# A change to a kernel

A Trainium2 kernel in raw Bass. Each change is traced through the code before it is run; then its result is given, and at the end why.

## The inputs

From the reference program:

~~~python
D_MODEL = 1024
BATCH = 1
SEQ = 256
DEPTH = 1
DEC_BATCH = 8
DEC_SEQ = 16
PAST_LEN = 256
CHUNK = 64
META = 16
HEAD_DIM = 64
MIX_WIDTH = D_MODEL
FOX_WIDTH = MIX_WIDTH // 2
FOX_HEADS = FOX_WIDTH // HEAD_DIM
DIFF_WIDTH = MIX_WIDTH - FOX_WIDTH
DIFF_HEADS = DIFF_WIDTH // (2 * HEAD_DIM)
N_IN = 3 * FOX_WIDTH + FOX_HEADS + 3 * DIFF_WIDTH
SPLITS = [int(i) for i in np.cumsum([FOX_WIDTH, FOX_WIDTH, FOX_WIDTH, FOX_HEADS, DIFF_WIDTH, DIFF_WIDTH, DIFF_WIDTH])[:-1]]
ROPE_THETA = 10000.0
Q_BLOCK = 128
N_EXPERTS = 32
TOP_K = 4
D_FF = D_MODEL
SWIGLU_LIMIT = 7.0
SWIGLU_ALPHA = 1.702
MOE_BLOCK = 128
RMS_EPS = 1e-6
FORGET_BIAS_INIT = 3.0
GAIN_NOISE = 0.01
LAMBDA_STD = 0.1
ROUTER_BIAS_STD = 0.01
BIAS_STD = 0.01
kernel_name = 'fox_diff_hybrid_stream_step'
F32 = jnp.float32
_drawn_inputs = setup_inputs
def setup_inputs(seed: int = 0) -> dict:
    key = jax.random.key(seed)
    ks = iter(jax.random.split(key, 32))
    def normal(shape, scale=1.0):
        return scale * jax.random.normal(next(ks), shape, F32)
    def gain(shape):
        return 1.0 + GAIN_NOISE * normal(shape)
    return {
        'x_prompt': normal((BATCH, SEQ, D_MODEL)),
        'x_sample': normal((DEC_BATCH, DEC_SEQ, D_MODEL)),
        'cache_fox_k': normal((DEPTH, DEC_BATCH, PAST_LEN, FOX_HEADS, HEAD_DIM)),
        'cache_fox_v': normal((DEPTH, DEC_BATCH, PAST_LEN, FOX_HEADS, HEAD_DIM)),
        'cache_fox_logf': jax.nn.log_sigmoid(FORGET_BIAS_INIT + normal((DEPTH, DEC_BATCH, PAST_LEN, FOX_HEADS))),
        'cache_diff_k': normal((DEPTH, DEC_BATCH, PAST_LEN, DIFF_HEADS, 2 * HEAD_DIM)),
        'cache_diff_v': normal((DEPTH, DEC_BATCH, PAST_LEN, DIFF_HEADS, 2 * HEAD_DIM)),
        'meta_tokens': normal((META, D_MODEL)),
        'attn_norm': gain((DEPTH, D_MODEL)),
        'w_in': normal((DEPTH, D_MODEL, N_IN), D_MODEL ** -0.5),
        'b_forget': FORGET_BIAS_INIT + normal((DEPTH, FOX_HEADS), 0.1),
        'fox_q_norm': gain((DEPTH, HEAD_DIM)),
        'fox_k_norm': gain((DEPTH, HEAD_DIM)),
        'diff_q_norm': gain((DEPTH, HEAD_DIM)),
        'diff_k_norm': gain((DEPTH, HEAD_DIM)),
        'lambda_q1': normal((DEPTH, HEAD_DIM), LAMBDA_STD),
        'lambda_k1': normal((DEPTH, HEAD_DIM), LAMBDA_STD),
        'lambda_q2': normal((DEPTH, HEAD_DIM), LAMBDA_STD),
        'lambda_k2': normal((DEPTH, HEAD_DIM), LAMBDA_STD),
        'diff_out_norm': gain((DEPTH, 2 * HEAD_DIM)),
        'w_out': normal((DEPTH, MIX_WIDTH, D_MODEL), MIX_WIDTH ** -0.5),
        'ffn_norm': gain((DEPTH, D_MODEL)),
        'w_router': normal((DEPTH, D_MODEL, N_EXPERTS), D_MODEL ** -0.5),
        'b_router': normal((DEPTH, N_EXPERTS), ROUTER_BIAS_STD),
        'w_gate_up': normal((DEPTH, N_EXPERTS, D_MODEL, 2 * D_FF), D_MODEL ** -0.5),
        'b_gate_up': normal((DEPTH, N_EXPERTS, 2 * D_FF), BIAS_STD),
        'w_down': normal((DEPTH, N_EXPERTS, D_FF, D_MODEL), D_FF ** -0.5),
        'b_down': normal((DEPTH, N_EXPERTS, D_MODEL), BIAS_STD),
    }
def setup_inputs(seed=0):
    import zlib
    import numpy as np
    out = dict(_drawn_inputs(seed))
    spreads = {}
    factors = {'fox_q_norm': 8.0,
     'fox_k_norm': 5.135,
     'diff_k_norm': 3.351,
     'b_gate_up': 8.0,
     'b_down': 8.0}
    for name, (base, spread) in spreads.items():
        noise = np.random.default_rng([zlib.crc32(name.encode()), seed]).standard_normal(out[name].shape)
        drawn = base * np.exp(spread * noise) if base else spread * noise
        out[name] = __import__('jax').numpy.asarray(drawn.astype(out[name].dtype))
    for name, factor in factors.items():
        out[name] = (out[name] * factor).astype(out[name].dtype)
    return out
~~~

## The kernel

This version passes the check below. Parts that the changes do not touch are left out, as marked.

~~~python
import concourse.bass as bass
from concourse import mybir
from contextlib import ExitStack
F32 = mybir.dt.float32
I32 = mybir.dt.int32
U32 = mybir.dt.uint32
ACT = mybir.ActivationFunctionType
ALU = mybir.AluOpType
AX = mybir.AxisListType
D = 1024
META, SEQ, BATCH_D, NEW, PAST = 16, 256, 8, 16, 256
HD = 64
# ... lines 13 to 15 left out
P = 128
# ... lines 17 to 21 left out
NTOK = META + SEQ + P
NKEY_P = META + SEQ
NKEY_S = META + PAST + NEW
SLOTS = 64
PAIRS = E // 2
CHUNKS_OVER = 3 * P // SLOTS - 1
PIECES = 12
RING = 8
SLOT_W = 2048
PIECE_W = 4096
# ... lines 32 to 37 left out
def constants():
# ... lines 39 to 47 left out
    before = ((i[:, None] < i[None, :]) * 1.0).astype(np.float32)
# ... lines 49 to 61 left out
    half = HD // 2
# ... lines 63 to 72 left out
def build(nc, io, out):
    ctx = ExitStack()
    with ctx:
        arena_t = ctx.enter_context(nc.sbuf_tensor("arena", [P, 53200], F32))
        arena = arena_t[:, :]
        psum = ctx.enter_context(nc.psum_tensor("psum", [P, 8 * 512], F32))
        banks = [psum[:, 512 * i:512 * (i + 1)] for i in range(8)]
# ... lines 80 to 83 left out
        def at3(off, a, b):
            return at(off, a * b).rearrange("p (a b) -> p a b", a=a)
# ... lines 86 to 89 left out
        base = RING * PIECE_W
        C = {}
# ... lines 92 to 104 left out
        lf_new = at3(take(64), 8, 8)
        lf = at3(take(32), 4, 8)
# ... lines 107 to 110 left out
        stat = at(take(48), 48)
        xeps = stat[:, 36:40]
        nc0 = take(NKEY_P)
        hnT = at3(take(8 * NTOK), 8, NTOK)
        hn0 = cur - 8 * NTOK
        oT = at3(hn0, 8, 3 * P)
        o_rows = at(hn0 + 8 * 3 * P, P)
        a0 = cur
        qT = [at3(a0, 4, SEQ), at3(a0 + 1024, 4, SEQ)]
        kT = [at3(a0 + 2048, 4, NTOK), at3(a0 + 3648, 4, NTOK)]
        qS = [at(a0 + 5248 + 1024 * g, 1024).rearrange("p (j b c) -> p j b c", j=4, b=8) for g in range(2)]
        V = at(a0 + 7296, 2048).rearrange("p (t g n) -> p t g n", t=2, g=2)
        v3 = [at(a0 + 9344 + 1024 * i, 1024).rearrange("p (g n) -> p g n", g=2) for i in range(2)]
# ... lines 124 to 130 stand in the diff
        pT2 = [at3(5 * PIECE_W + 1632 + 768 * i, 2, 384) for i in range(2)]
        assert a0 + 15328 <= 53200
        t0 = a0 + 11392
        sq = at(t0, 512)
# ... lines 135 to 138 left out
        gains = at3(t0 + 3072, 4, HD)
        lamv = at3(t0 + 3328, 4, HD)
        rot = at(t0 + 3584, 256).rearrange("p (t c h) -> p t c h", t=4, c=2)
        ss8 = at3(t0 + 3840, 2, 8)
# ... lines 143 to 146 left out
        nc_p = at(nc0, NKEY_P)
        w_ff = at3(a0 + 9344, 8, 32)
        ffc = at(a0 + 9600, NTOK)
        ffv, ffl = at3(a0 + 10000, 4, 8), at3(a0 + 10032, 4, 8)
# ... lines 151 to 179 left out
        before, places = C["causal"], C["chunk"][:, 0:SLOTS]
# ... lines 181 to 184 left out
        ident = C["ident"]
# ... lines 186 to 204 left out
        bias_done, bias_kept, chunk_kept = sem("bias_done"), sem("bias_kept"), sem("chunk_kept")
# ... lines 206 to 213 left out
        z_scaled, z_T, zT_copied, ff_done = sem("z_scaled"), sem("z_T"), sem("zT_copied"), sem("ff_done")
        gain_ready, zero_ready, meta_v = sem("gain_ready"), sem("zero_ready"), sem("meta_v")
        lg_v, lg_a, lf_ready, lam_v, lam_a, comb_ready = [sem(n) for n in
            ("lg_v", "lg_a", "lf_ready", "lam_v", "lam_a", "comb_ready")]
        kc_T, kc_v, kc_a, kc_g = sem("kc_T"), sem("kc_v"), sem("kc_a"), sem("kc_g")
        scored, maxed, exped, normed, turned, turn_copied, mixed, mix_copied = [sem(n) for n in
# ... lines 220 to 234 left out
        meta0 = len(units)
        units += [(bi, *BLOCKS[bi][1:], 0) for bi in META_BLOCKS]
        units += [(5, *BLOCKS[5][1:], t) for t in (1, 2, 3)]
        NU = len(units)
        def upto(pred, n):
            return sum(1 for x in units[:n] if pred(x))
        def rows_of(u):
            bi, _, _, t = units[u]
# ... lines 243 to 248 left out
        def is_n(x):
# ... lines 250 to 254 left out
        def free_zo(eng, u, o):
            before = o_before(u, o % 2)
            if before:
                i = before[-1]
                if is_n(units[i]):
                    eng.wait_ge(z_T, upto(is_n, i + 1))
# ... lines 261 to 270 left out
        att = [dict(where="p", g=g, j=j, qt=qt, nk=META + P * (qt + 1))
               for j in range(4) for qt in range(2) for g in range(2)]
        NP = len(att)
        att += [dict(where="s", g=g, b=b, nk=NKEY_S, s=2 * b + g) for b in range(BATCH_D) for g in range(2)]
        NA = len(att)
# ... lines 276 to 286 left out
        def S_pair(i):
            return psum[:, 1024 * (i % 2):1024 * (i % 2 + 1)].rearrange("p (a n) -> p a n", a=2)
# ... lines 289 to 332 left out
        def _(sp):
            sp.dma_start(ident, io["consts"][:, 0:P]).then_inc(s_ident, 16)
# ... lines 335 to 340 left out
            def load_first(k0, arrived):
                c0 = BLOCKS[0][0]
                sp.dma_start(slot(k0 // 4).rearrange("p (k n) -> p k n", k=4),
                             io["w_in"][0, P * k0:P * (k0 + 4), c0:c0 + W].rearrange("(k p) n -> p k n", p=P)
                             ).then_inc(arrived, 16)
# ... lines 346 to 373 left out
            for u, (bi, kind, g, t) in enumerate(units):
# ... lines 375 to 379 left out
                if kind == "k":
                    sp.wait_ge(z_out, upto(is_n, u + 1))
                    sp.dma_start(dst, zo[upto(is_o, u) % 2][rows_of(u)]).then_inc(s_store[upto(is_o, u) % 2], 16)
                elif kind == "v":
                    sp.wait_ge(z_copied, u + 1 - upto(is_n, u + 1))
                    src = V[:, t - 1, g] if t in (1, 2) else zo[upto(is_o, u) % 2][rows_of(u)]
                    which = s_vout if t in (1, 2) else s_store[upto(is_o, u) % 2]
                    sp.dma_start(dst, src).then_inc(which, 16)
# ... lines 388 to 401 left out
                if u == 6:
                    sp.wait_ge(lf_ready, 1)
# ... lines 404 to 418 left out
            for i in range(2):
                sp.wait_ge(s_store[i], 16 * stores_on(NU, i))
# ... lines 421 to 428 left out
            for b in range(2, BATCH_D + 2):
# ... lines 430 to 432 left out
                if b >= 4:
                    sp.wait_ge(mixed, NP + 2 * (b - 4) + 2)
# ... lines 435 to 437 left out
            sp.wait_ge(kc_g, 2 * BATCH_D)
# ... lines 439 to 441 left out
            for s in (3, 5, 4):
                if s == 4:
                    sp.wait_ge(maxed, NA - 1)
                sp.dma_start(piece_slot(s), piece_src(0, s - LEAD)).then_inc(ring_in[s], 16)
            sp.wait_ge(mixed, NA)
# ... lines 447 to 456 left out
            def refill(it, j):
                q = (j + RING) % (2 * PIECES)
                sp.wait_ge(piece_done, it * (2 * PIECES) + (j + 1))
                pair = it * 2 + (2 if j + RING >= 2 * PIECES else 0) + q // PIECES
                s = (q + LEAD) % RING
                sp.dma_start(piece_slot(s), piece_src(pair, q % PIECES)).then_inc(ring_in[s], 16)
# ... lines 463 to 477 left out
            def over(p, r, at_):
                sp.wait_ge(piece_done, at_(PIECES, 0))
                for q in range(PIECES):
                    s, _, use = over_slot(q)
# ... lines 482 to 490 left out
        def _(g_):
# ... lines 492 to 500 left out
            for u, (bi, kind, g, t) in enumerate(units):
# ... lines 502 to 511 left out
                g_.wait_ge(z_scaled, upto(is_n, u + 1))
# ... lines 513 to 518 left out
            g_.wait_ge(zT_copied, upto(is_n, NU))
# ... lines 520 to 524 left out
            for i in range(2):
                g_.wait_ge(s_store[i], 16 * stores_on(NU, i))
            nc.gpsimd.memset(stat[:, 44:45], -0.5)
            def keys(s):
# ... lines 529 to 531 left out
                else:
                    g_.wait_ge(scored, NP + s - 1)
                nc.gpsimd.tensor_copy(kTc[g][:, :, META + PAST:], kT[g][:, :, NKEY_P + NEW * b:NKEY_P + NEW * (b + 1)]
                                      ).then_inc(kc_g, 1)
# ... lines 536 to 564 left out
            def first_two():
                pr = pRK[0][:, 0:2]
                g_.wait_ge(first_table, 1)
                nc.gpsimd.tensor_copy(pr, RK[:, 0:2, 0:2]).then_inc(p_first, 1)
# ... lines 569 to 610 left out
            g_.wait_ge(bias_kept, 4)
# ... lines 612 to 626 left out
        def _(ac):
# ... lines 628 to 640 left out
            def hn_evac(t):
                r0, n = TILES[t]
                ac.wait_ge(xT_done, X_ORDER.index(t) + 1)
                for k in range(4):
                    last = nc.scalar.activation(hnT[:, k, r0:r0 + n], banks[2 * t][:, P * k:P * k + n], ACT.Copy,
                                                scale=gcol[:, k:k + 1])
# ... lines 647 to 664 left out
            def log_gates():
                for f, i in ((ACT.Exp, 1), (ACT.Ln, 2)):
                    ac.wait_ge(lg_v, i)
                    nc.scalar.activation(ffl, ffl, f).then_inc(lg_a, 1)
                    if i == 1:
                        ac.wait_ge(lam_v, 1)
                        nc.scalar.activation(stat[:, 10:12], stat[:, 10:12], ACT.Exp).then_inc(lam_a, 1)
            def zT_evac(u):
                bi, kind, g, t = units[u]
                r0, n = TILES[t]
                m = upto(is_n, u)
                bank = banks[2 + m % 2][:, :].rearrange("p (j r) -> p j r", j=4)
                ac.wait_ge(z_T, m + 1)
                if kind == "k":
                    nc.scalar.activation(kT[g][:, :, r0:r0 + n], bank[:, :, 0:n], ACT.Copy).then_inc(zT_copied, 1)
                elif t < 3:
                    nc.scalar.activation(qT[g][:, :, P * (t - 1):P * t], bank, ACT.Copy).then_inc(zT_copied, 1)
                else:
                    for i in range(2):
                        half = slice(64 * i, 64 * i + 64)
# ... lines 685 to 690 stand in the diff
                n = TILES[t][1]
                rw = rows_of(u)
                z = z_bank(u)[rw, :]
                m = upto(is_n, u)
                ac.wait_ge(z_done, u + 1)
                if kind != "v":
# ... lines 697 to 703 left out
                    late.append(u)
                else:
                    if t in (1, 2):
                        dst = V[:, t - 1, g]
                    else:
                        o = upto(is_o, u)
                        free_zo(ac, u, o)
                        dst = zo[o % 2][rw]
                    nc.scalar.activation(dst, z, ACT.Copy, scale=stat[rw, t:t + 1]).then_inc(z_copied, 1)
# ... lines 713 to 722 stand in the diff
                    log_gates()
            while late:
                zT_evac(late.pop(0))
            def kc_evac(s):
                ac.wait_ge(kc_T, 2 * s + 2)
                if s == 1:
                    for i in range(2):
                        ac.wait_ge(s_store[i], 16 * stores_on(NU, i))
                if s >= 2:
# ... lines 732 to 754 stand in the diff
                if i >= 2:
                    ac.wait_ge(mixed, i - 1)
                tiles = key_tiles(x)
                nf = len(tiles) - 1
                nr = tiles[-1][1]
                if x["where"] == "p" and x["g"] == 0:
# ... lines 761 to 764 left out
                if x["where"] == "p":
                    src, dst = banks[4][:, 0:384], pT2[i % 2][:, 0]
                else:
                    src, dst = banks[2 + i % 2][:, 0:384], pT[i % 2].rearrange("p j r -> p (j r)")
                nc.scalar.activation(dst[:, 0:P * nf], src[:, 0:P * nf], ACT.Copy)
                nc.scalar.activation(dst[0:nr, 2 * P:3 * P], src[0:nr, 2 * P:3 * P], ACT.Copy).then_inc(turn_copied, 1)
            def square_rows(i):
                n = rms_no[i]
                ac.wait_ge(mixed, i + 1)
                if n >= 1:
                    ac.wait_ge(o_sq, n)
                if n >= 2:
# ... lines 777 to 783 stand in the diff
                    exps(i + 2)
                if i == -1:
                    kc_evac(0)
                if NP < i + 3 < NA:
                    kc_evac(i + 3 - NP)
                if NP <= i + 2 < NA:
                    exps(i + 2)
                if NP - 2 <= i < NA:
# ... lines 792 to 794 left out
            def square(t):
                ac.wait_ge(y_added, 2 * t + 2)
                nc.scalar.activation(junk2, y[:, t], ACT.Square, accum_out=stat[:, 20 + t:21 + t]).then_inc(h_sq, 1)
            def square_half(hf):
                ac.wait_ge(y_added, 5 + hf)
                c = (22, 46)[hf]
                nc.scalar.activation(junk2[:, 0:512], y[:, 2, 512 * hf:512 * hf + 512], ACT.Square,
                                     accum_out=stat[:, c:c + 1]).then_inc(h_sq, 1)
            def scale(t):
                ac.wait_ge(h_rc, t + 1)
                nc.scalar.activation(x2n[:, t].rearrange("s (k p) -> s p k", k=8), y[:, t].rearrange("s (p k) -> s p k", k=8),
                                     ACT.Copy, scale=stat[:, 24 + t:25 + t]).then_inc(h_n, 1)
# ... lines 807 to 813 left out
            def gates(t):
                ac.wait_ge(top_done, t + 1)
                nc.scalar.activation(rt[:, 64 + 16 * t:68 + 16 * t], rt[:, 16 * t:16 * t + 4], ACT.Exp,
                                     bias=stat[:, 28 + t:29 + t], accum_out=stat[:, 32 + t:33 + t]).then_inc(gate_done, 1)
# ... lines 818 to 830 left out
            def gathered(at_, u):
                ac.wait_ge(xg_done, at_(2, 1))
                for k in range(4):
                    nc.scalar.activation(XT[u][:, k], banks[6][:, P * k:P * (k + 1)], ACT.Copy,
                                         scale=gcol_x[:, k:k + 1]).then_inc(xg_a, 1)
            def pair(at_, u, next_at=None):
                for n in range(4):
                    ac.wait_ge(glu_ready, at_(4, n + 1))
                    nc.scalar.activation(sg[n % 2], tg[n % 2], ACT.Sigmoid, scale=1.702).then_inc(sig_ready, 1)
                if next_at:
                    gathered(next_at, 1 - u)
                ac.wait_ge(actT_done, at_(2, 1))
                nc.scalar.activation(actT[:, 0:4], banks[4].rearrange("p (c s) -> p c s", c=4), ACT.Copy).then_inc(actT_a, 1)
                ac.wait_ge(selT_done, at_(1, 1))
                nc.scalar.activation(gT, banks[3][:, 0:384], ACT.Copy).then_inc(selT_copied, 1)
                ac.wait_ge(down_done, at_(1, 1))
                nc.scalar.activation(rows[:, 0:512], banks[0], ACT.Copy).then_inc(rows_a, 1)
# ... lines 848 to 858 left out
        def _(ve):
# ... lines 860 to 919 left out
            def gate_logs():
# ... lines 921 to 924 left out
                nc.vector.tensor_tensor(lf, ffv, ffl, ALU.subtract).then_inc(lf_ready, 1)
                ve.wait_ge(lf_ready, 1)
                nc.vector.tensor_copy(lf_new[0:META], lf[0:META, 0:1].to_broadcast([META, 8, 8])).then_inc(lf_ready, 1)
            def gate_sums():
                ve.wait_ge(ncp_done, 1)
                link(nc.vector.tensor_copy(nc_p[0:8], banks[6][0:8, 0:NKEY_P]))
                nc.vector.tensor_copy(nc_p[32:40], nc_p[0:8]).then_inc(lf_ready, 1)
            def keep_bias(p):
# ... lines 933 to 938 left out
                nc.vector.tensor_tensor(T0[p][:, :, META:], B[:, :, META:META + P], causal, ALU.add
                                        ).then_inc(bias_kept, 1)
# ... lines 941 to 989 left out
            ve.wait_ge(bias_kept, 4)
            ve.wait_ge(cum_done, 1)
            nc.vector.tensor_copy(ncs[0:64], banks[7][0:64, 0:NKEY_S]).then_inc(ncs_ready, 1)
            def kc_evac(s):
                ve.wait_ge(kc_T, 2 * s + 1)
                if s == 1:
                    for i in range(2):
                        ve.wait_ge(s_store[i], 16 * stores_on(NU, i))
                if s >= 2:
                    ve.wait_ge(scored, NP + s - 1)
                nc.vector.tensor_copy(kTc[s % 2][:, :, 0:P],
                                      kc_bank(s, 0).rearrange("p (j r) -> p j r", j=4)).then_inc(kc_v, 1)
            def maxes(i):
                x = att[i]
                ve.wait_ge(scored, i + 1)
                c = 12 + 2 * (i % 3)
                if x["where"] == "p":
                    if x["g"] == 1:
                        ve.wait_ge(chunk_kept, 1)
                    if i >= 3:
                        ve.wait_ge(turned, i - 2)
                    for a in range(2):
                        last = nc.vector.tensor_tensor_reduce(
                            out=probs2[i % 3][:, a, 0:x["nk"]], in0=S_pair(i)[:, a, 0:x["nk"]], in1=masked(x, a),
                            scale=-1.0, scalar=3.0e38, op0=ALU.add, op1=ALU.min, accum_out=stat[:, c + a:c + a + 1])
                    last.then_inc(maxed, 1)
                    return
                else:
                    out_, src = stat[:, c:c + 1], banks[i % 2][:, 0:x["nk"]]
                if i >= 3:
                    ve.wait_ge(exped, i - 2)
                if x["g"] == 0:
                    ve.wait_ge(spread, 1)
                    ve.wait_ge(turned, i - 2)
                    nc.vector.tensor_tensor_reduce(out=probs[i % 3][:, 0:x["nk"]], in0=src, in1=TS[:, x["b"]], scale=-1.0,
                                                   scalar=3.0e38, op0=ALU.add, op1=ALU.min, accum_out=out_
                                                   ).then_inc(maxed, 1)
                    return
                nc.vector.tensor_reduce(out_, src, AX.X, ALU.max, negate=True).then_inc(maxed, 1)
            def norms(i):
                x = att[i]
                c = 18 + 2 * (i % 3)
                ve.wait_ge(exped, i + 1)
                if x["where"] == "s":
                    pr = probs[i % 3][:, 0:x["nk"]]
                    link(nc.vector.reciprocal(stat[:, c:c + 1], stat[:, c:c + 1]))
                    nc.vector.tensor_scalar(pr, pr, stat[:, c:c + 1], None, ALU.mult).then_inc(normed, 1)
                    return
                pr = [probs2[i % 3][:, a, 0:x["nk"]] for a in range(2)]
                link(nc.vector.reciprocal(stat[:, c:c + 2], stat[:, c:c + 2]))
                if x["g"] == 0:
                    for a in range(2):
                        last = nc.vector.tensor_scalar(pr[a], pr[a], stat[:, c + a:c + a + 1], None, ALU.mult)
                else:
                    nc.vector.tensor_tensor(stat[:, c + 1:c + 2], stat[:, c + 1:c + 2], stat[:, 11:12], ALU.mult)
                    link(nc.vector.tensor_scalar(pr[0], pr[0], stat[:, c:c + 1], None, ALU.mult))
                    last = nc.vector.scalar_tensor_tensor(out=pr[0], in0=pr[1], scalar=stat[:, c + 1:c + 2], in1=pr[0],
                                                          op0=ALU.mult, op1=ALU.add)
                last.then_inc(normed, 1)
# ... lines 1049 to 1066 left out
            def o_evac(i):
                x = att[i]
                ve.wait_ge(o_turned, rows_no[i] + 1)
                turned_ = banks[6 + i % 2][:, 256:384]
                if x["where"] == "p":
                    nc.vector.tensor_scalar(oT[:, 4 + x["j"], P * x["qt"]:P * (x["qt"] + 1)], turned_,
                                            gcol[:, 16:17], None, ALU.mult).then_inc(mix_copied, 1)
                    return
                cols = slice(SEQ + NEW * x["b"], SEQ + NEW * (x["b"] + 1))
                Ov = turned_.rearrange("p (j i q) -> p j i q", j=4, i=2)
                if x["g"] == 0:
                    for i2 in range(2):
                        half = slice(64 * i2, 64 * i2 + 64)
                        ins = nc.vector.tensor_copy(oT[half, 0:4, cols], Ov[half, :, i2, :])
# ... lines 1081 to 1087 stand in the diff
                    kc_evac(i + 3 - NP)
                if 0 <= i + 2 < NA:
                    maxes(i + 2)
                if i == -1:
# ... lines 1092 to 1098 stand in the diff
                if i - 2 in rows_no:
                    rows_evac(i - 2)
            def residual(n):
                t, hf = n // 2, n % 2
                ve.wait_ge(o_done, n + 1)
                cols = slice(512 * hf, 512 * hf + 512)
# ... lines 1105 to 1179 left out
            def pair(at_, u, next_at=None):
                K = 8
                n0 = [0]
                def lk(ins):
                    n0[0] += 1
                    ins.then_inc(e_step, 1)
                    ve.wait_ge(e_step, at_(K, n0[0]))
                def product(n):
                    ve.wait_ge(sig_ready, at_(4, n + 1))
                    nc.vector.tensor_tensor(act_rows[:, 32 * n:32 * (n + 1)],
                                            ta[n % 2].rearrange("s (p q) -> s p q", q=8),
                                            sg[n % 2].rearrange("s (p q) -> s p q", q=8), ALU.mult
                                            ).then_inc(act_ready, 1)
                for n in range(4):
                    if n < 3:
                        ve.wait_ge(h_done, at_(3, n + 1))
                    else:
                        ve.wait_ge(piece_done, at_(PIECES, 8))
                    H = banks[n]
                    nc.vector.tensor_scalar(tg[n % 2], H[:, 0:512:2], 7.0, None, ALU.min).then_inc(glu_ready, 1)
                    lk(nc.vector.tensor_scalar(tl[n % 2], H[:, 1:512:2], 7.0, -7.0, ALU.min, ALU.max))
                    lk(nc.vector.scalar_tensor_tensor(out=ta[n % 2], in0=tl[n % 2], scalar=1.0, in1=tg[n % 2],
                                                      op0=ALU.add, op1=ALU.mult))
                    if n >= 1:
                        product(n - 1)
                product(3)
                assert n0[0] == K
                if next_at:
                    gathered(next_at, 1 - u)
                ve.wait_ge(actT_done, at_(2, 2))
                nc.vector.tensor_copy(actT[:, 4:8], banks[5].rearrange("p (c s) -> p c s", c=4)).then_inc(actT_v, 1)
                ve.wait_ge(piece_done, at_(PIECES, PIECES))
                nc.vector.tensor_copy(rows[:, 512:1024], banks[1]).then_inc(rows_v, 1)
                for n in range(6):
                    t, hf = n // 2, n % 2
                    cols = slice(512 * hf, 512 * hf + 512)
                    ve.wait_ge(scat_done, at_(6, n + 1))
                    nc.vector.tensor_tensor(y[:, t, cols], banks[4 + n % 2], y[:, t, cols], ALU.add).then_inc(y_added, 1)
# ... lines 1218 to 1232 left out
        def _(pe):
            mm = nc.tensor.matmul
            pe.wait_ge(s_ident, 16)
            pe.wait_ge(s_vec, 48)
            nc.tensor.transpose(banks[0][:, 480:497], vecs[0:17], ident[0:17, 0:17]).then_inc(vec_T, 1)
# ... lines 1238 to 1261 left out
            def gate_cumulate():
                pe.wait_ge(lf_ready, 1)
                R, later = banks[6][0:8], C["cumul"][:, P:P + 1]
                mm(R[:, 0:META], lf[0:META, 0], C["cumul"][0:META, 0:META], start=True, stop=False, skip_group_check=True)
                mm(R[:, META:NKEY_P], lf[0:META, 0], later[0:META].to_broadcast([META, SEQ]), start=True, stop=False,
                   skip_group_check=True)
                mm(R[:, META:META + P], lf[:, 1], C["cumul"][:, 0:P], start=False, stop=False, skip_group_check=True)
                mm(R[:, META + P:NKEY_P], lf[:, 1], later.to_broadcast([P, P]), start=False, stop=False,
                   skip_group_check=True)
                mm(R[:, META + P:NKEY_P], lf[:, 2], C["cumul"][:, 0:P], start=False, stop=True,
                   skip_group_check=True).then_inc(ncp_done, 1)
            def turn_z(u):
                bi, kind, g, t = units[u]
                n = TILES[t][1]
                m = upto(is_n, u)
                pe.wait_ge(z_out, m + 1)
                if m >= 2:
                    pe.wait_ge(zT_copied, m - 1)
                for j in range(4):
                    last = nc.tensor.transpose(banks[2 + m % 2][:, P * j:P * j + n],
                                               zo[upto(is_o, u) % 2][rows_of(u), P * j:P * (j + 1)],
                                               ident[rows_of(u), rows_of(u)])
                last.then_inc(z_T, 1)
            def keep_table(p):
                pe.wait_ge(lf_ready, 3)
                if p >= 1:
                    pe.wait_ge(bias_kept, p)
                for a in range(2):
                    hs = slice(32 * a, 32 * a + 8)
                    last = mm(S_pair(0)[:, a, 0:NKEY_P], ident[hs, 2 * p + 33 * a:2 * p + 33 * a + 1].to_broadcast([8, P]),
                              nc_p[hs, 0:NKEY_P], start=True, stop=True)
                last.then_inc(bias_done, 1)
            def cum_cached():
                pe.wait_ge(z_copied, NU - upto(is_n, NU) - 3)
                pe.wait_ge(z_read, upto(is_n, NU))
# ... lines 1297 to 1299 left out
                mm(R[:, 0:NKEY_S], lf_new[0:META + NEW].rearrange("p b h -> p (b h)"), C["cumul_s"][0:META + NEW, :],
                   start=True, stop=False, skip_group_check=True)
                for t in range(2):
                    w = lf_cache[:, t].rearrange("p b h -> p (b h)")
                    mm(R[:, P * t:P * (t + 1)], w, C["cumul"][:, 0:P], start=False, stop=False, skip_group_check=True)
                    later = C["cumul"][:, P:P + 1]
                    if t == 0:
                        mm(R[:, P:PAST], w, later.to_broadcast([P, P]), start=False, stop=False, skip_group_check=True)
# ... lines 1308 to 1318 stand in the diff
                        for b, block_ in enumerate(META_BLOCKS):
                            wv = slot(2 * block_, 2).rearrange("p (k n) -> p k n", k=8)
                            last = mm(banks[7][32 * b:32 * b + META, :], hnT[:, k, 0:META], wv[:, k],
                                      start=(k == 0), stop=(k == 7))
                            if k == 7:
                                last.then_inc(z_done, 1)
                elif t != 0:
# ... lines 1326 to 1334 left out
                    if len(wide) >= 2:
                        i = wide[-2]
                        if is_n(units[i]):
                            pe.wait_ge(z_read, upto(is_n, i + 1))
                        else:
                            pe.wait_ge(z_copied, i + 1 - upto(is_n, i + 1))
                    wv = slot(2 * bi, 2).rearrange("p (k n) -> p k n", k=8)
# ... lines 1342 to 1347 stand in the diff
                    late.append(u)
                if u in TABLE_AT:
                    keep_table(TABLE_AT[u])
                newest = u - 1 if u < meta0 else -1 if u < meta0 + 4 else meta0 if u < NU - 1 else u
                while late and late[0] <= newest:
                    turn_z(late.pop(0))
# ... lines 1354 to 1358 left out
                    gate_rows()
                if u == 6:
                    gate_cumulate()
# ... lines 1362 to 1368 stand in the diff
                pe.wait_ge(s_ck[b % 2], 32 * (b // 2 + 1))
                if s >= 1:
                    pe.wait_ge(kc_v, s)
                    pe.wait_ge(kc_a, s)
                else:
                    pe.wait_ge(ncs_ready, 1)
                if 1 <= s <= 3:
                    pe.wait_ge(turn_copied, NP - 3 + s)
                for t in range(2):
                    for j in range(4):
# ... lines 1379 to 1409 stand in the diff
                if i == 0:
                    pe.wait_ge(kc_v, 1)
                    pe.wait_ge(kc_a, 1)
                    pe.wait_ge(z_copied, NU - upto(is_n, NU))
                if x["where"] == "p":
                    if NP - 2 <= i:
                        pe.wait_ge(kc_v, i - NP + 4)
                        pe.wait_ge(kc_a, i - NP + 4)
                    if i >= 1:
                        pe.wait_ge(turn_copied, i)
                    for a in range(2 - x["g"]):
                        for c, n, place in key_tiles(x):
                            last = nc.tensor.transpose(banks[4 + a][0:n, P * place:P * (place + 1)],
                                                       probs2[i % 3][:, a, c:c + n], ident)
                    last.then_inc(turned, 1)
                    return
                pe.wait_ge(turn_copied, i - 1)
                pr = probs[i % 3]
                joined = x["g"] == 1
                for c, n, place in key_tiles(x):
                    cols = pr[:, c:c + n]
# ... lines 1431 to 1435 left out
                last.then_inc(turned, 1)
            def mix(i):
# ... lines 1438 to 1443 left out
                if x["where"] == "p":
                    if i == 0:
                        pe.wait_ge(meta_v, 4)
                        pe.wait_ge(z_copied, NU - upto(is_n, NU))
                    v0 = P * x["j"]
                    for n_, (c, n, place) in enumerate(tiles):
                        first, final = n_ == 0, n_ == len(tiles) - 1
                        vr = V[:, place, g] if place < 2 else v3[0][0:META, g]
                        if g == 0:
                            for a in range(2):
                                last = mm(O[64 * a:64 * a + 64, 0:P], vr[:, v0 + 64 * a:v0 + 64 * a + 64],
                                          pT2[i % 2][0:n, a, P * place:P * (place + 1)], start=first, stop=final)
                        else:
                            last = mm(O[:, 0:P], pT2[i % 2][0:n, 0, P * place:P * (place + 1)], vr[:, v0:v0 + P],
                                      start=first, stop=final)
                else:
# ... lines 1460 to 1463 left out
                    for n_, (c, n, place) in enumerate(tiles):
                        for j in range(4):
                            vc = slice(P * j, P * (j + 1))
                            v = cache[b % 2][:, 2 * g + 1, place, vc] if place < 2 else v3[b % 2][0:n, g, vc]
                            last = mm(O[32 * j:32 * j + 32, 0:P], pt[0:n, place, 32 * j:32 * j + 32], v,
                                      start=(n_ == 0), stop=(n_ == len(tiles) - 1))
                last.then_inc(mixed, 1)
# ... lines 1471 to 1476 stand in the diff
                    pe.wait_ge(y_added, n - 1)
                for k in range(8):
                    if k in then:
                        then[k]()
                    wv = slot(k // 2).rearrange("p (k n) -> p k n", k=2)
# ... lines 1482 to 1488 stand in the diff
                    scores(i + 2)
# ... lines 1490 to 1495 stand in the diff
                if 0 <= i - 1 < NA:
                    mix(i - 1)
                if i == NA:
                    pe.wait_ge(mix_copied, copy_no[NP - 1])
                    pe.wait_ge(s_wout, 64)
                    project_out(0)
                if i == NA + 1:
                    project_out(1)
                if i - 2 >= NP:
                    turn_out(i - 2)
            def turn_rows(t, ks=tuple(range(8))):
# ... lines 1507 to 1510 left out
                for k in ks:
                    last = nc.tensor.transpose(turned_row(k), y[:, t, P * k:P * (k + 1)], ident)
# ... lines 1513 to 1522 left out
            def ranks_of_two():
# ... lines 1524 to 1527 left out
                mm(R[:, E:2 * E], before, M[:, 1], start=False, stop=False, skip_group_check=True).then_inc(rank_done, 1)
                for t in range(2):
                    mm(banks[4][:, 0:E], C["ones"], M[:, t], start=(t == 0), stop=False)
            def ranks_of_last():
# ... lines 1532 to 1534 left out
                mm(R[:, 2 * E:3 * E], before, M[:, 2], start=False, stop=True, skip_group_check=True).then_inc(rank_done, 1)
            def totals():
                mm(banks[4][:, 0:E], C["ones"], M[:, 2], start=False, stop=True).then_inc(rank_done, 1)
# ... lines 1538 to 1549 left out
            pe.wait_ge(mix_copied, NA)
# ... lines 1551 to 1565 left out
            def gather(at_, u):
                pe.wait_ge(sel_ready, at_(1, 1))
                for k in range(8):
                    for t in range(3):
                        last = mm(banks[6 + k // 4][:, P * (k % 4):P * (k % 4 + 1)], x2n[:, t, P * k:P * (k + 1)],
# ... lines 1571 to 1577 stand in the diff
                        pe.wait_ge(xg_a, at_(4, 1))
                    if (k, n) == (1, 0):
                        pe.wait_ge(own_ready, at_(1, 1))
                        for n_ in range(4):
                            grp = slice(E * n_, E * (n_ + 1))
                            mm(banks[n_], own_e[u][grp], bgu4[grp], start=False, stop=False, skip_group_check=True)
# ... lines 1584 to 1589 stand in the diff
                        half = slice(SLOTS * x, SLOTS * (x + 1))
                        c0 = 2 * FF * (k % 2) + 512 * n
                        last = mm(banks[n][half], XT[u][:, k, half], piece_slot(s[x])[:, c0:c0 + 512],
                                  start=(k == 0), stop=(k == 7), skip_group_check=True)
# ... lines 1594 to 1596 left out
                        last.then_inc(h_done, 1)
                if next_at:
                    gather(next_at, 1 - u)
                pe.wait_ge(act_ready, at_(4, 2))
# ... lines 1601 to 1606 stand in the diff
                    last = nc.tensor.transpose(banks[4 + c // 4][:, P * (c % 4):P * (c % 4 + 1)],
                                               act[:, P * c:P * (c + 1)], ident)
                    if c % 4 == 3:
                        last.then_inc(actT_done, 1)
                pe.wait_ge(selg_ready, at_(1, 1))
                for t in range(3):
                    last = nc.tensor.transpose(banks[3][:, P * t:P * (t + 1)], selg[u][:, t], ident)
                last.then_inc(selT_done, 1)
                pe.wait_ge(actT_a, at_(1, 1))
                for i in range(2):
                    if i == 1:
                        pe.wait_ge(actT_v, at_(1, 1))
                    s = [arrived(8 + 2 * i + x) for x in range(2)]
                    for hf in range(2):
                        for c in range(4):
                            for x in range(2):
                                half = slice(SLOTS * x, SLOTS * (x + 1))
                                w = piece_slot(s[x])[:, D * c + 512 * hf:D * c + 512 * (hf + 1)]
                                last = mm(banks[hf][half], actT[:, 4 * i + c, half], w, start=False,
                                          stop=(i == 1 and c == 3), skip_group_check=True)
# ... lines 1627 to 1631 left out
                for n in range(6):
# ... lines 1633 to 1635 left out
                    elif n == 1:
# ... lines 1637 to 1639 left out
                    mm(banks[4 + n % 2], gT[:, P * t:P * (t + 1)], rows[:, 512 * hf:512 * hf + 512],
                       start=True, stop=True).then_inc(scat_done, 1)
            def main(it, u, at_, nx):
                def arrived(r):
                    q = PIECES * u + r
# ... lines 1645 to 1651 stand in the diff
                    s, uses, use = over_slot(r)
                    before_ = 16 * PAIRS * PIECES // RING
                    pe.wait_ge(ring_in[s], at_(16 * uses, before_ + 16 * (use + 1) - PAIRS * 16 * uses))
                    return s
                pe.wait_ge(y_added, at_(6, Y_BASE))
                gather(at_, 0)
                pair(at_, 0, arrived)
# ... lines 1659 to 1675 left out
    consts, rot, before = constants()
# ... lines 1677 to 1685 left out
~~~

## The check

Each version is built for the chip and then run in the instruction-level simulator with its race detector on. The run must end, and the outputs must be finite and agree with the reference within bounds. A version can fail by a data race, a semaphore race, a deadlock, NaN or inf, wrong values, a read of memory that it has not written, or a refusal by the build. The simulator fills memory that was never written with NaN and refuses most reads of bytes that still belong to an earlier tile. The race detector takes semaphore waits and drains, with what follows from them, as order. Queue order serves between TensorE's matmuls and transposes, except in the row-tile case below; on another engine it does not order a compute instruction's write after an earlier compute instruction's read, whatever the distance. It also counts as data races, when nothing orders them, two engines on one PSUM bank and 32-partition quadrant, reads included; two matmuls from different row tiles of one tiling mode into one bank and quadrant; and two Pool instructions in which different Q7 cores both read or both write the same 16 partitions, the cores being counted from each operand's start partition. A wait on an engine's compute instruction covers its earlier compute instructions. Most reads of SBUF or PSUM bytes last written under another tensor's name are refused, padding included.

## Change 1, to the kernel above

~~~diff
--- before.py
+++ after.py
@@ -124,7 +124,7 @@
         kTc = [at3(a0 + 11392 + 1152 * g, 4, NKEY_S) for g in range(2)]
         probs = [at(a0 + 13696 + 288 * i, 288) for i in range(3)]
         pT = [at3(a0 + 14560 + 384 * i, 3, 128) for i in range(2)]
-        probs2 = [at3(5 * PIECE_W + 544 * i, 2, NKEY_P) for i in range(3)]
+        probs2 = [at3(4 * PIECE_W + 2304 + 544 * i, 2, NKEY_P) for i in range(3)]
         T1 = [at3(3 * PIECE_W + 544 * p, 2, NKEY_P) for p in range(4)]
         T0 = [at3(3 * PIECE_W + 2176 + 288 * p, 2, META + P) for p in range(4)]
         TD = [at(3 * PIECE_W + 3328, META + P), at(3 * PIECE_W + 3472, NKEY_P)]
@@ -685,6 +685,23 @@
                         last = nc.scalar.activation(qS[g][half, :, :, 16 * i:16 * i + 16],
                                                     bank[half].rearrange("p j (b i) -> p j b i", b=8), ACT.Copy)
                     last.then_inc(zT_copied, 1)
+            def exps(i):
+                x = att[i]
+                ac.wait_ge(maxed, i + 1)
+                if i >= 3:
+                    ac.wait_ge(turned, i - 2)
+                c = 2 * (i % 3)
+                if x["where"] == "p":
+                    for a in range(2):
+                        last = nc.scalar.activation(probs2[i % 3][:, a, 0:x["nk"]], probs2[i % 3][:, a, 0:x["nk"]], ACT.Exp,
+                                                    scale=-1.0, bias=stat[:, 12 + c + a:13 + c + a],
+                                                    accum_out=stat[:, 18 + c + a:19 + c + a])
+                else:
+                    pr = probs[i % 3][:, 0:x["nk"]]
+                    src = pr if x["g"] == 0 else banks[i % 2][:, 0:x["nk"]]
+                    last = nc.scalar.activation(pr, src, ACT.Exp, scale=-1.0 if x["g"] == 0 else 1.0,
+                                                bias=stat[:, 12 + c:13 + c], accum_out=stat[:, 18 + c:19 + c])
+                last.then_inc(exped, 1)
             ac.wait_ge(zero_ready, 2)
             late = []
             for u, (bi, kind, g, t) in enumerate(units):
@@ -713,10 +730,12 @@
                     if t == 0:
                         for i in range(2):
                             nc.scalar.activation(v3[i][0:META, g], z, ACT.Copy, scale=stat[rw, t:t + 1]).then_inc(meta_v, 1)
-                while late and late[0] <= u - 2:
-                    zT_evac(late.pop(0))
                 if u == NU - 3:
                     nc.scalar.activation(stat[:, 40:41], stat[:, 8:9], ACT.Exp)
+                if u == NU - 2:
+                    exps(0)
+                while late and late[0] <= u - 2 and (u >= NU - 2 or late[0] < meta0 + 2):
+                    zT_evac(late.pop(0))
                 if u == 1:
                     meta_rows()
                 if u == LOG_UNIT:
@@ -732,23 +751,6 @@
                     ac.wait_ge(scored, NP + s - 1)
                 nc.scalar.activation(kTc[s % 2][:, :, P:2 * P],
                                      kc_bank(s, 1).rearrange("p (j r) -> p j r", j=4), ACT.Copy).then_inc(kc_a, 1)
-            def exps(i):
-                x = att[i]
-                ac.wait_ge(maxed, i + 1)
-                if i >= 3:
-                    ac.wait_ge(turned, i - 2)
-                c = 2 * (i % 3)
-                if x["where"] == "p":
-                    for a in range(2):
-                        last = nc.scalar.activation(probs2[i % 3][:, a, 0:x["nk"]], probs2[i % 3][:, a, 0:x["nk"]], ACT.Exp,
-                                                    scale=-1.0, bias=stat[:, 12 + c + a:13 + c + a],
-                                                    accum_out=stat[:, 18 + c + a:19 + c + a])
-                else:
-                    pr = probs[i % 3][:, 0:x["nk"]]
-                    src = pr if x["g"] == 0 else banks[i % 2][:, 0:x["nk"]]
-                    last = nc.scalar.activation(pr, src, ACT.Exp, scale=-1.0 if x["g"] == 0 else 1.0,
-                                                bias=stat[:, 12 + c:13 + c], accum_out=stat[:, 18 + c:19 + c])
-                last.then_inc(exped, 1)
             def turn_evac(i):
                 x = att[i]
                 ac.wait_ge(turned, i + 1)
@@ -777,7 +779,7 @@
                     ac.wait_ge(o_ms, n - 1)
                 nc.scalar.activation(osq, banks[6 + i % 2][:, 0:P], ACT.Square,
                                      accum_out=stat[:, n % 2:n % 2 + 1]).then_inc(o_sq, 1)
-            for i in range(-2, NA + 2):
+            for i in range(-1, NA + 2):
                 if 0 <= i < NP - 2:
                     turn_evac(i)
                 if 0 <= i + 2 < NP:
@@ -1081,7 +1083,9 @@
                 else:
                     ins = nc.vector.tensor_scalar(oT[:, 4:8, cols], Ov[:, :, 0, :], gcol[:, 16:17], None, ALU.mult)
                 ins.then_inc(mix_copied, 1)
-            for i in range(-2, NA + 3):
+            maxes(0)
+            norms(0)
+            for i in range(-1, NA + 3):
                 if i - 3 >= NP:
                     o_evac(i - 3)
                 if NP < i + 3 < NA:
@@ -1092,7 +1096,7 @@
                     kc_evac(0)
                 if i - 3 in rows_no and i - 3 < NP:
                     o_evac(i - 3)
-                if 0 <= i + 1 < NA:
+                if 0 < i + 1 < NA:
                     norms(i + 1)
                 if 0 <= i - 1 < NA and not by_rows(i - 1):
                     mix_evac(i - 1)
@@ -1308,11 +1312,38 @@
                     last = mm(R[:, PAST + META:NKEY_S], w, later.to_broadcast([P, NEW]), start=False, stop=(t == 1),
                               skip_group_check=True)
                 last.then_inc(cum_done, 1)
+            def scores(i):
+                x = att[i]
+                if i == 0:
+                    pe.wait_ge(bias_kept, 4)
+                elif NP + 2 > i >= 2:
+                    pe.wait_ge(maxed, i - 1)
+                elif i >= 2:
+                    pe.wait_ge(maxed if x["g"] == 0 else exped, i - 1)
+                nk = x["nk"]
+                g = x["g"]
+                if x["where"] == "p":
+                    q0, j = P * x["qt"], x["j"]
+                    for a in range(2):
+                        half = slice(64 * a, 64 * a + 64)
+                        last = mm(S_pair(i)[:, a, 0:nk], qT[g][half, j, q0:q0 + P], kT[g][half, j, 0:nk],
+                                  start=True, stop=True)
+                else:
+                    b, s = x["b"], x["s"]
+                    S = banks[i % 2]
+                    pe.wait_ge(kc_v, s + 1)
+                    pe.wait_ge(kc_a, s + 1)
+                    pe.wait_ge(kc_g, s + 1)
+                    for j in range(4):
+                        last = mm(S[32 * j:32 * j + 32, 0:nk], qS[g][:, j, b, :], kTc[g][:, j, :], start=True, stop=True)
+                last.then_inc(scored, 1)
             late = []
             for u, (bi, kind, g, t) in enumerate(units):
                 r0, n = TILES[t]
                 if u == NU - 1:
                     cum_cached()
+                    pe.wait_ge(zT_copied, upto(is_n, meta0 + 1))
+                    scores(0)
                 if u == meta0:
                     pe.wait_ge(s_win[5], 16)
                     for k in range(8):
@@ -1342,6 +1373,8 @@
                     for k in range(8):
                         if u == 0 and k == 4:
                             pe.wait_ge(s_win0b, 16)
+                        if u == NU - 1 and k == 4:
+                            turn_z(late.pop(0))
                         last = mm(z_bank(u), hnT[:, k, r0:r0 + n], wv[:, k], start=(k == 0), stop=(k == 7))
                     last.then_inc(z_done, 1)
                 if kind != "v":
@@ -1362,7 +1395,6 @@
             while late:
                 turn_z(late.pop(0))
             pe.wait_ge(zT_copied, upto(is_n, NU))
-            pe.wait_ge(lf_ready, 3)
             pe.wait_ge(comb_ready, 1)
             def turn_cache(s):
                 b, g = s // 2, s % 2
@@ -1379,31 +1411,6 @@
                         last = nc.tensor.transpose(kc_bank(s, t)[:, P * j:P * (j + 1)],
                                                    cache[b % 2][:, 2 * g, t, P * j:P * (j + 1)], ident)
                     last.then_inc(kc_T, 1)
-            def scores(i):
-                x = att[i]
-                if i == 0:
-                    pe.wait_ge(bias_kept, 4)
-                elif NP + 2 > i >= 2:
-                    pe.wait_ge(maxed, i - 1)
-                elif i >= 2:
-                    pe.wait_ge(maxed if x["g"] == 0 else exped, i - 1)
-                nk = x["nk"]
-                g = x["g"]
-                if x["where"] == "p":
-                    q0, j = P * x["qt"], x["j"]
-                    for a in range(2):
-                        half = slice(64 * a, 64 * a + 64)
-                        last = mm(S_pair(i)[:, a, 0:nk], qT[g][half, j, q0:q0 + P], kT[g][half, j, 0:nk],
-                                  start=True, stop=True)
-                else:
-                    b, s = x["b"], x["s"]
-                    S = banks[i % 2]
-                    pe.wait_ge(kc_v, s + 1)
-                    pe.wait_ge(kc_a, s + 1)
-                    pe.wait_ge(kc_g, s + 1)
-                    for j in range(4):
-                        last = mm(S[32 * j:32 * j + 32, 0:nk], qS[g][:, j, b, :], kTc[g][:, j, :], start=True, stop=True)
-                last.then_inc(scored, 1)
             def turn_probs(i):
                 x = att[i]
                 pe.wait_ge(normed, i + 1)
@@ -1471,6 +1478,9 @@
             def turn_out(i):
                 pe.wait_ge(o_copied, rows_no[i] + 1)
                 nc.tensor.transpose(banks[6 + i % 2][:, 256:384], o_rows, ident).then_inc(o_turned, 1)
+            def keep_busy(bank, columns, times=1):
+                for _ in range(times):
+                    mm(bank, ident, arena[:, base:base + columns], start=True, stop=True, skip_group_check=True)
             def project_out(n, then={}):
                 t, hf = n // 2, n % 2
                 if n >= 2:
@@ -1482,7 +1492,7 @@
                     last = mm(banks[4 + n % 2], oT[:, k, P * t:P * (t + 1)], wv[:, k % 2, 512 * hf:512 * hf + 512],
                               start=(k == 0), stop=(k == 7))
                 last.then_inc(o_done, 1)
-            for i in range(-2, NA + 2):
+            for i in range(-1, NA + 2):
                 if NP < i + 3 < NA:
                     turn_cache(i + 3 - NP)
                 if 0 <= i + 2 < NA:
@@ -1490,6 +1500,8 @@
                 if i == -1:
                     turn_cache(0)
                 if i - 3 in rows_no and i - 3 < NP:
+                    if i % 2 == 0 and i < NP - 2:
+                        keep_busy(banks[5][:, 0:P], P, 1 + (i % 4 == 2))
                     turn_out(i - 3)
                 if 0 <= i < NA:
                     turn_probs(i)
@@ -1571,7 +1583,7 @@
                                   sel[u][:, t], start=(t == 0), stop=(t == 2))
                     if k % 4 == 3:
                         last.then_inc(xg_done, 1)
-            def pair(at_, u, arrived, next_at=None):
+            def pair(at_, u, arrived, next_at=None, last_one=False):
                 steps = [(k, n) for k in range(6) for n in range(4)] + [(k, n) for n in range(4) for k in (6, 7)]
                 for k, n in steps:
                     if (k, n) == (0, 0):
@@ -1584,6 +1596,8 @@
                         pe.wait_ge(xg_a, at_(4, 4))
                     if (k, n) == (4, 0):
                         pe.wait_ge(xg_v, at_(1, 1))
+                    if (k, n) == (6, 0) and last_one:
+                        keep_busy(banks[7], 512, 2)
                     if k % 2 == 0 and n == 0:
                         s = [arrived(k + x) for x in range(2)]
                     for x in range(2):
@@ -1601,6 +1615,8 @@
                 for hf in range(2):
                     grp = slice(E * hf, E * (hf + 1))
                     mm(banks[hf], own_e[u][grp], bdn2[grp], start=True, stop=False, skip_group_check=True)
+                if last_one:
+                    keep_busy(banks[7], 512)
                 pe.wait_ge(y_added, at_(6, Y_BASE))
                 pe.wait_ge(act_ready, at_(4, 4))
                 for c in range(8):
@@ -1645,7 +1661,7 @@
                     s = (q + LEAD) % RING
                     pe.wait_ge(ring_in[s], it * (16 * 3) + 16 * (q // RING + 1))
                     return s
-                pair(at_, u, arrived, nx)
+                pair(at_, u, arrived, nx, nx is None)
             run_pairs(pe, main)
             def over(p, r_, at_):
                 def arrived(r):
~~~

### Trace

**1. The hunks, in order.**
- `probs2` moves from `5 * PIECE_W` to `4 * PIECE_W + 2304`.
- ACT: `exps` is defined earlier. `exps(0)` runs at `u == NU - 2`, and the z evacuations get an extra condition and come after it.
- ACT: the later `exps` definition goes, and the loop starts at -1.
- DVE: `maxes(0)` and `norms(0)` precede the loop, which starts at -1. `norms(0)` is skipped inside.
- PE: `scores` moves up. `scores(0)` runs at `u == NU - 1` after a `zT_copied` wait.
- PE: one `turn_z` goes between k=3 and k=4 of the last unit.
- PE: the `lf_ready` 3 wait goes, and the loop starts at -1.
- PE: `keep_busy` writes `banks[5]` in attention and `banks[7]` in the pair marked `last_one`.

**2. `probs2` addresses.** 4·4096+2304 = 18688. The three buffers are 18688–19232, 19232–19776 and 19776–20320, and slot 5 begins at 20480. T1 covers 12288–14464, T0 14464–15616, and TD ends at 16032. `pT2` begins at 22112. `TS` is declared out of view; its eight 288-word rows need 2304 words, which fits the chosen offset exactly if it starts slot 4. None of the printed tensors meets the new range.

**3. Are block 4's weights dead when `maxes(0)` writes there?** Block 4 is `slot(8, 2)`, words 16384–20480. It is read by wide units before `meta0` and, if a meta block, at `u == meta0`. The last three units read block 5 only. `maxes(0)` waits `scored` 1, incremented after all of these, and a wait covers PE's earlier instructions. The old place lay in block 5, still being read by unit NU-1, so the move is needed. Later, SP refills slot 4 after `maxed` NA-1. Sample `maxes` with g = 0 had by then waited for `turned` values beyond NP, so the last `probs2` read is over. Closed.

**4. What kinds are the units?** `cum_cached` waits `z_read` for all n-units before unit NU-1 is issued, and `z_copied` for all v-units but three. That fits only if NU-3, NU-2 and NU-1 are v. NU = meta0+7. The passing PE code turns nothing newer than `meta0` before NU-1, while the old ACT evacuated `late[0] <= u - 2`. Were meta0+1 an n-unit, ACT at u=meta0+3 would wait for its turn before copying NU-3, and PE's unit NU-1 waits for that copy: a cycle in a version that passes. So the meta order is n, v, then an n-unit at meta0+2 or meta0+3.

**5. Does ACT cycle with PE at the new `exps(0)`?** ACT at NU-3 = meta0+4 copies its v, then evacuates only `late[0] < meta0 + 2`, so `meta0` is done and the later n-unit stays. At NU-2 it copies, then waits `maxed` 1. PE at NU-1:
- `cum_cached` needs copies up to meta0+3 only.
- `pe.wait_ge(zT_copied, upto(is_n, meta0 + 1))` is met by the evacuation of `meta0`, whose turn PE issued at u=meta0+4.
- `scores(0)` then runs, and DVE signals `maxed`.

ACT is released and waits `z_T` of the remaining n-unit. PE issues that turn at k=4 of NU-1; its matmuls need only unit NU-3's copy, already given. No cycle. At ACT's NU-1 the `free_zo` wait on `z_T` is met by the same turn, which precedes `z_done` NU.

**6. Is `late` right at k=4?** At PE u=NU-3, `newest = meta0` empties everything up to `meta0`. One n-unit remains; `late.pop(0)` finds it, and the loops after find nothing. `turn_z` waits `z_out` m+1 and `zT_copied` m-1, so its bank's reader (m-2) has finished. It uses `banks[2 + m % 2]`. `turn_probs(0)` waits for every `z_copied` before touching banks 4 and 5, which suggests that the z banks are those; `z_bank` itself is left out. Interrupting an accumulation by a write in another bank does not touch its written bits: by the Trainium skill's PSUM page a `first_mm` clears only its own bank and quadrants.

**7. Operands and banks of `scores(0)`.** It reads `qT[0]` columns 0–127 and `kT[0]` columns 0–143. The prompt parts were evacuated before `meta0`. The 16 meta keys come from a g=0 k-block, which must be `META_BLOCKS[0]`; that list is left out. The output is banks 0 and 1, last read by `keep_bias`, and `bias_kept` 4 orders that. Could a table be scheduled at NU-1, making this wait impossible? `TABLE_AT` is left out. DVE also waits `bias_kept` 4 only before its `cum_done` copy, so that does not settle it. The printed lines show no such entry.

**8. DVE chain.** After its units DVE waits `cum_done`, copies `ncs`, then `maxes(0)` waits `scored` 1. It has g=0, so no `chunk_kept` wait is needed. `norms(0)` waits `exped` 1, given by ACT at NU-2. The loop at i=-1 runs `maxes(1)` and `kc_evac(0)`; `0 < i + 1` skips a second `norms(0)`; at i=0 `norms(1)` runs. `exps(0)` writes stat 18 and 19 and reads 12 and 13; visible unit-phase users are columns 0–3, 8, 10–11 and 40. Counts per item stay one each for `scored`, `maxed`, `exped` and `normed`.

**9. Loop starts and removed wait.** At old i=-2 the only work was `scores(0)`, `maxes(0)` and `exps(0)`, each now done ahead. i=-1 gives item 1 on all three engines. The removed `lf_ready` 3 is already waited on in each `keep_table`. The remaining `zT_copied` wait for all n-units still guards `scores(1)`, which needs `kT[1]`.

**10. `keep_busy` in attention.** It fires for even i below NP-2 = 14 with i-3 in `rows_no`, at i=4 for example. Bank 5 was last written by `turn_probs(2)` and is read in the evacuation of item 2. `turn_probs(3)` waited `turn_copied` 3, counting items 0 to 2, so that read is finished. Next, `turn_probs(4)` overwrites bank 5 from PE, full rows both times, so queue order serves. The same holds at i=12. `turn_cache(1)` starts at i=14; `turn_cache(0)` was evacuated before `turn_probs(0)`. Closed.

**11. Its SBUF operand.** `arena[:, base:base+128]` starts at 32768, where the constants area begins; the consts DMA begins with `ident`. The layout lines are left out, so whether the later 512-column read stays within settled constants cannot be added up. `causal` and `chunk` are reused for `before` and `places`, but PE consumed `before` during ranking, prior to the expert pairs. No printed write in a pair targets that range.

**12. `keep_busy` in the last pair.** At (6, 0) it writes `banks[7]`. Its data came from `gather`, k=4 to 7; PE waited `xg_v` at (4, 0), so the DVE read is done. `last_one` is `nx is None`, so no next gather has filled bank 7 inside this pair. The second call, after the `bdn2` matmuls, finds the same state. A following overflow gather writes from PE with `start` set. 512 fp32 columns is exactly one bank, 128 by 128 stationary: legal. Results are discarded.

**13. Weighing.** No cycle or unordered access follows from the printed lines. The riskiest new access is `scores(0)` with DVE's write into the relocated `probs2` while unit NU-1 still runs. The lines that close it are `pe.wait_ge(zT_copied, upto(is_n, meta0 + 1))` and the `scored` wait in `maxes`. The remaining exposure is in `TABLE_AT`, the order of `META_BLOCKS`, and the constants layout. A pass is forecast.

Verdict before the run: it passes the check (chance of passing: 80 in 100).

### Result

The version passed the check. It also gave the right result on a Trainium2 chip.

## Why change 1 passed

A near version failed with a data race:

~~~text
PsumBankConflict: PSUM bank conflict (core 0): Activation READ(psum) and the earlier PE WRITE(psum) both use PSUM bank 5, partitions 0-31, and nothing orders them: the earlier instruction is PE instruction #351 and engine Activation is only synchronized with PE instructions through #350.
Prior Instruction I-3834 :  PE Matmult out=[dt.float32@psum_set+2944:[[4096, 128], [1, 128]]] in=[dt.float32@arena_set+32768:[[53200, 128], [1, 128]], dt.float32@arena_set+32768:[[53200, 128], [1, 128]]] start_tensor_calc=True stop_tensor_calc=True tile_size=(128, 128) tile_position=(0, 0) 
[cut]
~~~

From that version to this one:

~~~diff
--- before.py
+++ after.py
@@ -1493,5 +1493,4 @@
                               start=(k == 0), stop=(k == 7))
                 last.then_inc(o_done, 1)
-            spare = banks[5][:, 3 * P:4 * P]
             for i in range(-1, NA + 2):
                 if NP < i + 3 < NA:
@@ -1502,11 +1501,9 @@
                     turn_cache(0)
                 if i - 3 in rows_no and i - 3 < NP:
-                    if i in (6, 10):
-                        keep_busy(spare, P, 2)
+                    if i % 2 == 0 and i < NP - 2:
+                        keep_busy(banks[5][:, 0:P], P, 1 + (i % 4 == 2))
                     turn_out(i - 3)
                 if 0 <= i < NA:
                     turn_probs(i)
-                if i in (4, 8, 12):
-                    keep_busy(spare, P)
                 if 0 <= i - 1 < NA:
                     mix(i - 1)
~~~

The easiest place to break is the attention `keep_busy`, a PE write into bank 5, whose results ACT reads. In this version it stands before `turn_probs(i)`, at even i from 4 to 12. Item i-1 then has g = 1, and `for a in range(2 - x["g"])` turns it into bank 4 only. Bank 5 therefore last held item i-2. `turn_probs(i - 1)` had already executed `pe.wait_ge(turn_copied, i)` with its own index, the value i-1, which counts items 0 to i-2. That read is finished.

The near version also called `keep_busy(spare, P)` after `turn_probs(i)` for i in (4, 8, 12). The `turned` increment sits on the last transpose, so ACT may evacuate banks 4 and 5 of the g = 0 item while the extra matmul writes. The message fits: output 2944 = 5·512 + 384 is `spare`, and ACT is synchronised only through PE #350 while the write is #351. The item is likely 4. Disjoint columns did not help: the message and the Trainium skill's PSUM page both count by bank and quadrant.

In the last pair, bank 7 is protected by `pe.wait_ge(xg_v, at_(1, 1))`.

The trace in hindsight. The forecast was right. Step 10 decided it: "`turn_probs(3)` waited `turn_copied` 3, counting items 0 to 2" puts bank 5's last reader before the filler; the near version's extra call lacked such a wait for the evacuation of the item just turned. It did not spell out that item 3 uses bank 4 alone, though "last written by `turn_probs(2)`" implies it. Steps 2, 6, 7 and 11 leaned on left-out lines: the place of `TS`, `z_bank`, `TABLE_AT` with `META_BLOCKS`, and the constants layout. The pass shows that none of them breaks the check, and the message puts both operands of the filler matmul at word 32768, as step 11 placed `ident`. The chip run is reported as right separately; no chip run of the near version is shown.

To carry over. When a filler matmul is added to a PSUM bank, find that bank's last reader on another engine and check that a wait before the filler covers it. Placing it after the increment that releases the reader, with no wait for that reader in between, collides even in unused columns of the bank when both touch the same quadrant.
